# A change to a kernel

A Trainium2 kernel in Tile. Each change is traced through the code before it is run; then its result is given, and at the end why.

## The inputs

From the reference program:

~~~python
D_MODEL = 1024
BATCH = 1
SEQ = 512
DEPTH = 1
GRID_W = 64
CTX_LEN = 256
D_MIX = D_MODEL
HEAD_DIM = 64
D_NA = D_MIX // 2
D_RW = D_MIX - D_NA
H_NA = D_NA // HEAD_DIM
H_RW = D_RW // HEAD_DIM
NA_KH = 8
NA_KW = 16
NA_CB = 16
NA_CBW = 2 * NA_CB
RW_LORA_W = 64
RW_LORA_A = 64
RW_LORA_G = 128
N_DIR = 2
D_RW_IN = 3 * D_RW + N_DIR * (RW_LORA_W + RW_LORA_A) + RW_LORA_G
D_IN = 3 * D_NA + D_RW_IN
MOE_GROUPS = 4
MOE_PER_GROUP = 8
N_EXPERTS = MOE_GROUPS * MOE_PER_GROUP
MOE_TOPK = 2
D_EXPERT = 512
ROPE_THETA = 10000.0
NORM_EPS = 1e-6
RW_LN_EPS = 64e-5
NEG = -1e30
kernel_name = 'hymba_natten_rwkv7_hmoe_dit_block'
_drawn_inputs = setup_inputs
def setup_inputs(seed: int = 0) -> dict:
    key = jax.random.key(seed)
    ks = iter(jax.random.split(key, 40))
    f32 = jnp.float32
    nrm = lambda shape, s: jax.random.normal(next(ks), shape, f32) * s
    L, D = DEPTH, D_MODEL
    w0_base = jnp.tile(-6.0 + 5.0 * jnp.linspace(0.0, 1.0, HEAD_DIM, dtype=f32) ** 0.9, H_RW)
    return {
        'x': nrm((BATCH, SEQ, D), 1.0),
        'c': nrm((BATCH, D), 1.0),
        'ctx': nrm((BATCH, CTX_LEN, D), 1.0),
        'c_ctx': nrm((D,), 1.0),
        'w_mod': nrm((L, D, 6 * D), 0.5 * D ** -0.5),
        'b_mod': nrm((L, 6 * D), 0.02),
        'norm1_g': 1.0 + nrm((L, D), 0.02),
        'norm2_g': 1.0 + nrm((L, D), 0.02),
        'w_in': nrm((L, D, D_IN), D ** -0.5),
        'na_q_g': 1.0 + nrm((L, HEAD_DIM), 0.02),
        'na_k_g': 1.0 + nrm((L, HEAD_DIM), 0.02),
        'na_rpb': nrm((L, H_NA, 2 * NA_KH - 1, 2 * NA_KW - 1), 0.2),
        'rw_mu_prev': 0.5 * jax.random.uniform(next(ks), (L, D_RW_IN), f32),
        'rw_mu_next': 0.5 * jax.random.uniform(next(ks), (L, D_RW_IN), f32),
        'rw_w0': w0_base + nrm((L, N_DIR, D_RW), 0.1),
        'rw_w_up': nrm((L, N_DIR, RW_LORA_W, D_RW), 0.1),
        'rw_a0': nrm((L, N_DIR, D_RW), 0.1),
        'rw_a_up': nrm((L, N_DIR, RW_LORA_A, D_RW), RW_LORA_A ** -0.5),
        'rw_g_up': nrm((L, RW_LORA_G, D_RW), RW_LORA_G ** -0.5),
        'rw_k_k': 0.85 + nrm((L, D_RW), 0.02),
        'rw_k_a': 1.0 + nrm((L, D_RW), 0.02),
        'rw_r_k': nrm((L, H_RW, HEAD_DIM), 0.1),
        'rw_ln_g': 1.0 + nrm((L, D_RW), 0.02),
        'rw_ln_b': nrm((L, D_RW), 0.02),
        'w_out': nrm((L, D_MIX, D), D_MIX ** -0.5),
        'moe_wg': nrm((L, D, MOE_GROUPS), D ** -0.5),
        'moe_bg': nrm((L, MOE_GROUPS), 0.01),
        'moe_we': nrm((L, MOE_GROUPS, D, MOE_PER_GROUP), D ** -0.5),
        'moe_be': nrm((L, MOE_GROUPS, MOE_PER_GROUP), 0.01),
        'moe_w1': nrm((L, N_EXPERTS, D, D_EXPERT), D ** -0.5),
        'moe_w3': nrm((L, N_EXPERTS, D, D_EXPERT), D ** -0.5),
        'moe_w2': nrm((L, N_EXPERTS, D_EXPERT, D), D_EXPERT ** -0.5),
    }
def setup_inputs(seed=0):
    import zlib
    import numpy as np
    out = dict(_drawn_inputs(seed))
    spreads = {}
    factors = {'b_mod': 2.728,
     'norm1_g': 7.693,
     'norm2_g': 12.977,
     'na_q_g': 8.0,
     'na_k_g': 22.587,
     'na_rpb': 21.734,
     'rw_w_up': 4.942,
     'rw_a0': 8.0,
     'rw_k_k': 200.0,
     'rw_k_a': 200.0,
     'rw_ln_g': 200.0,
     'rw_ln_b': 200.0,
     'moe_bg': 33.839,
     'moe_be': 38.545}
    for name, (base, spread) in spreads.items():
        noise = np.random.default_rng([zlib.crc32(name.encode()), seed]).standard_normal(out[name].shape)
        drawn = base * np.exp(spread * noise) if base else spread * noise
        out[name] = __import__('jax').numpy.asarray(drawn.astype(out[name].dtype))
    for name, factor in factors.items():
        out[name] = (out[name] * factor).astype(out[name].dtype)
    return out
~~~

## The kernel

This version passes the check below. Parts that the changes do not touch are left out, as marked.

~~~python
import numpy as np
from contextlib import ExitStack
import concourse.bass as bass
import concourse.tile as tile
from concourse import mybir
from concourse._compat import with_exitstack
F32 = mybir.dt.float32
F32R = mybir.dt.float32r
I32 = mybir.dt.int32
BF16 = mybir.dt.bfloat16
AF = mybir.ActivationFunctionType
ALU = mybir.AluOpType
# ... lines 13 to 15 left out
D = 1024
KT = 8
SEQ = 512
CTX = 256
TOK = SEQ + CTX
NEG = -1e30
EPS = 1e-6
# ... lines 23 to 26 left out
def const_pack():
# ... lines 28 to 33 left out
    for k in range(2):
        rows = slice(64 * k, 64 * k + 64)
# ... lines 36 to 79 left out
RW_TILES = ['wd', 'ad'] + [f'{s}{p}' for p in range(4) for s in 'krv'] + ['gd']
RW_COLS = {'wd': 1536, 'ad': 1664, 'gd': 1792}
# ... lines 82 to 116 left out
    o['w_in'] = np.stack([w[:, a:a + 128].reshape(8, 128, 128).transpose(1, 0, 2) for a in cols])
    o['wup'] = np.concatenate([np.asarray(i['rw_w_up'][0]), np.asarray(i['rw_w0'][0])[:, None]], 1)
    o['aup'] = np.asarray(i['rw_a_up'][0]).reshape(128, 512)
    o['gup'] = np.asarray(i['rw_g_up'][0])
    o['lngb'] = np.stack([np.asarray(i['rw_ln_g'][0]), np.asarray(i['rw_ln_b'][0])])
    o['bias'] = bias_layout(np.asarray(i['na_rpb'][0]))
    o['w_out'] = np.asarray(i['w_out'][0])
    we = np.asarray(i['moe_we'][0]).transpose(1, 0, 2).reshape(1024, 32)
    o['wge'] = np.ascontiguousarray(np.concatenate([np.asarray(i['moe_wg'][0]), we], 1).reshape(8, 128, 36).transpose(1, 0, 2))
    o['bge'] = np.concatenate([np.asarray(i['moe_bg'][0]), np.asarray(i['moe_be'][0]).reshape(32)])[None]
    it = np.arange(224)
    o['ovf'] = np.ascontiguousarray(np.broadcast_to(np.stack([it % 32, it // 32 * 64 + 64], 1).astype(np.float32), (128, 224, 2)))
    o['ovi'] = (it % 32).astype(np.int32)[None]
    o['w1'] = np.asarray(i['moe_w1'][0])
    o['w3'] = np.asarray(i['moe_w3'][0])
    o['w2'] = np.asarray(i['moe_w2'][0])
    return {k: np.ascontiguousarray(v) for k, v in o.items()}
# ... lines 134 to 139 stand in the diff
RING = (5, 4)
class K:
    def __init__(s, ctx, tc, A, out, dbg=None):
        s.ctx, s.tc, s.nc, s.A, s.out = ctx, tc, tc.nc, A, out
        s.dbg = dbg or {}
        s.strict, s.filler, s.early = False, None, False
    def dump(s, name, ap):
        if name in s.dbg:
            s.nc.sync.dma_start(s.dbg[name], ap)
    def mm(s, out, l, r, start=True, stop=True):
        i = s.nc.tensor.matmul(out, l, r, start=start, stop=stop)
        return s.tc.keep_in_program_order(i) if s.strict else i
    def tr(s, out, x, ident=None):
        i = s.nc.tensor.transpose(out, x, s.ident if ident is None else ident)
        return s.tc.keep_in_program_order(i) if s.strict else i
    def fill(s, us):
        while us > 0 and s.filler is not None:
            c = next(s.filler, None)
# ... lines 158 to 161 left out
    def ps(s, shape=(128, 512), tag='g', name='pg'):
        pool, bufs = s.banks[tag]
        return pool.tile(list(shape), F32, name=name, tag=tag, bufs=bufs)
    def psum_pool(s, name, **tags):
        es = ExitStack()
        pool = es.enter_context(s.tc.tile_pool(name=name, bufs=1, space=PSUM, reuse_waits="tile"))
        for t, n in tags.items():
            s.banks[t] = (pool, n)
        return es
    def act(s, out, in_, f=AF.Copy, **k):
        return s.nc.scalar.activation(out, in_, f, **k)
    def rsqrt(s, y, v, t):
        ve = s.nc.vector
        ve.tensor_scalar(t.bitcast(I32), v.bitcast(I32), 1, None, op0=ALU.logical_shift_right)
        ve.tensor_scalar(y.bitcast(I32), t.bitcast(I32), -1.0, float(0x5f3759df), op0=ALU.mult, op1=ALU.add)
        for _ in range(3):
            ve.tensor_tensor(t, v, y, ALU.mult)
            ve.scalar_tensor_tensor(t, t, -0.5, y, op0=ALU.mult, op1=ALU.mult)
            ve.scalar_tensor_tensor(y, t, 1.5, y, op0=ALU.add, op1=ALU.mult)
# ... lines 181 to 184 left out
    def run(s):
        tc, nc, ctx = s.tc, s.nc, s.ctx
        L = s.L = ctx.enter_context(tc.tile_pool(name="keep", bufs=1, side="left"))
        s.dram = ctx.enter_context(tc.tile_pool(name="dram", bufs=1, space=DRAM))
        s.banks = {}
        ctx.enter_context(s.psum_pool("psi", ip=2, nt=1, rm=1))
# ... lines 191 to 194 left out
        s.ident = s.cst[:, C_ID:C_ID + 128]
        dt = s.dram.tile
        s.AR = dt([12, 128, 2, 4, 128], F32, name="ARd")
        s.BK = dt([12, 128, 2, 4, 128], F32, name="BKd")
        s.TT = dt([12, 128, 2, 4, 64], F32, name="TTd")
        s.VD = dt([768, 512], F32, name="VDd")
        s.NV = dt([768, 512], F32, name="NVd")
        s.QT = dt([4, 128, 512], F32, name="QTd")
        s.KTd = dt([4, 128, 768], F32, name="KTd")
        s.bonus = L.tile([128, 4, 8], F32, name="bonus")
        s.dec = L.tile([128, 192], F32, name="dec")
        s.gs = L.tile([128, 512], F32, name="gs")
        s.modv = L.tile([128, 16], F32, name="modv")
        s.gate = dt([2, 1024], F32, name="gated")
        s.small_params()
        A = ExitStack()
# ... lines 211 to 217 stand in the diff
        psa.close()
        s.psc = s.psum_pool("psc", ch=2, sp=2)
        s.mix = ExitStack()
        s.scan_and_attention(A)
        s.moe_phase(s.mix)
    def small_params(s):
        nc, L, prm = s.nc, s.L, s.prm
        s.mu0 = L.tile([128, 15], F32, name="mu0")
        nc.vector.tensor_tensor(s.mu0, prm[:, P_MU:P_MU + 15], prm[:, P_MU + 15:P_MU + 30], ALU.add)
        nc.vector.tensor_scalar(s.mu0, s.mu0, -1.0, 1.0, op0=ALU.mult, op1=ALU.add)
        s.qg = L.tile([128, 1], F32, name="qg")
        nc.vector.tensor_scalar(s.qg, prm[:, P_QG:P_QG + 1], 0.125, None, op0=ALU.mult)
        s.a0h = L.tile([128, 12], F32, name="a0h")
        nc.vector.tensor_scalar(s.a0h[:, 0:8], prm[:, P_A0:P_A0 + 8], 0.5, None, op0=ALU.mult)
        nc.vector.tensor_scalar(s.a0h[:, 8:12], prm[:, P_KA:P_KA + 4], 0.5, None, op0=ALU.mult)
        s.scc = L.tile([128, KT, 32], F32, name="scc")
        nc.vector.memset(s.scc, 0.0)
        t = L.tile([128, 16], F32, name="sct")
        cc = prm[:, P_CC:P_CC + 16]
        s.act(t, cc, AF.Tanh, scale=0.5)
        nc.vector.tensor_scalar(t, t, 0.5, 0.5, op0=ALU.mult, op1=ALU.add)
        nc.vector.tensor_tensor(s.scc[:, :, 0:2], t.rearrange("p (k m) -> p k m", m=2), cc.rearrange("p (k m) -> p k m", m=2), ALU.mult)
    def norm1(s):
        tc, nc = s.tc, s.nc
        with tc.tile_pool(name="p0", bufs=1, side="right", reuse_waits="tile") as P0:
            xs = []
            for i in range(6):
                xt = P0.tile([128, 1024], F32, name="xt", bufs=6)
# ... lines 246 to 277 stand in the diff
                mr = P0.tile([128, 512], F32, name="mr", bufs=2)
                s.act(mr, pm)
                pc = s.ps((128, 8), tag='nt', name="pc")
                for q in range(4):
                    s.mm(pc[:, 2 * q:2 * q + 2], mr[:, 128 * q:128 * q + 128], s.cst[:, C_SEL:C_SEL + 2])
                m = mc[:, j]
                for w in range(2):
                    b = P_BM + 8 * w + 2 * j
                    nc.vector.tensor_tensor(m[:, w], pc[:, 4 * w:4 * w + 4].rearrange("p (a b) -> p a b", b=2),
                                            s.prm[:, b:b + 2, None].to_broadcast([128, 2, 2]), ALU.add)
                nc.vector.scalar_tensor_tensor(m[:, 1], m[:, 1], 1.0, s.prm[:, P_N1 + 2 * j:P_N1 + 2 * j + 2, None].to_broadcast([128, 2, 2]),
                                               op0=ALU.add, op1=ALU.mult)
                for k in range(2):
                    kt = 2 * j + k
                    pl, pcx = s.ps(tag='pr', name="ptl"), s.ps((128, 256), tag='nt', name="ptc")
                    for i in range(6):
                        o = pl[:, i * 128:i * 128 + 128] if i < 4 else pcx[:, (i - 4) * 128:(i - 3) * 128]
                        s.tr(o, xs[i][:, kt * 128:kt * 128 + 128])
                    hs = P0.tile([128, TOK], F32, name="hs", bufs=2)
                    for z, (p, a, b) in enumerate(((pl, 0, 512), (pcx, 512, 768))):
                        sc, sh = m[:, 1, k, z:z + 1], m[:, 0, k, z:z + 1]
                        nc.vector.tensor_scalar(hs[:, a:b], p, sc, sh, op0=ALU.mult, op1=ALU.add)
                        s.act(s.hth[kt][:, a:b], p, AF.Identity, scale=sc, bias=sh)
                    nc.vector.tensor_tensor(s.htl[kt], hs, s.hth[kt].bitcast(F32), ALU.subtract)
# ... lines 302 to 304 left out
    def in_half(s, nm, b, tag, bufs):
        nc, PA = s.nc, s.PA
        w = PA.tile([128, 4, 128], F32, name="wraw", bufs=3)
        nc.sync.dma_start(w, s.A['w_in'][TILES.index(nm), :, 4 * b:4 * b + 4])
        wh = PA.tile([128, 4, 128], F32R, name=tag + "hi", bufs=bufs)
        wl = PA.tile([128, 4, 128], F32R, name=tag + "lo", bufs=bufs)
# ... lines 311 to 313 left out
    def in_load(s, nm, tag="w"):
        return [s.in_half(nm, b, "w", 4) for b in range(2)]
    def segs(s, nm):
        return [(0, 512)] + ([(512, 768)] if nm[0] in 'wakv' or nm[1] in 'kv' else [])
    def in_mm(s, nm, hs, tag='ip'):
        for a, b in s.segs(nm):
            pt = s.ps((128, b - a), tag=tag, name="ip")
            for kt in range(KT):
                wh, wl = hs[kt // 4]
                s.split_mm(pt, wh[:, kt % 4], wl[:, kt % 4], s.hth[kt][:, a:b], s.htl[kt][:, a:b], kt == 0, kt == KT - 1)
            yield pt, a, b
    def fill_tile(s, nm, tags, pts, swap=False):
# ... lines 326 to 329 left out
        pts += [(s.ps((128, b - a), tag=g, name="ip"), a, b) for g, (a, b) in zip(tags, segs)]
        for h in range(2):
            wh, wl = s.ahead.pop(0)
            for pt, a, b in (pts[::-1] if swap and h else pts):
                for k in range(4):
                    kt = 4 * h + k
                    s.split_mm(pt, wh[:, k], wl[:, k], s.hth[kt][:, a:b], s.htl[kt][:, a:b], kt == 0, kt == KT - 1)
                    if h == 0 or k < 3 or pt is not pts[0 if swap else -1][0]:
                        yield (b - a) * 3 / 2400
            if s.queue:
                s.ahead.append(s.in_half(*s.queue.pop(0), "f", 2))
# ... lines 341 to 348 left out
    def rwkv_prep(s):
        tc, nc, L, PA = s.tc, s.nc, s.L, s.PA
        with tc.tile_pool(name="pb", bufs=1, side="right", reuse_waits="tile") as PB:
            s.PB = PB
            wd = PB.tile([128, TOK], F32, name="ks", bufs=2)
            for x in s.first['wd']:
                s.shift('wd', wd, *x)
            s.th = []
            for d in range(2):
                t = PB.tile([65, TOK], F32, name=f"th{d}")
                nc.gpsimd.memset(t[64:65, :], 1.0)
                s.act(t[0:64, :], wd[64 * d:64 * d + 64, :], AF.Tanh)
                s.th.append(t)
            s.ad = PB.tile([128, TOK], F32, name="ad")
            for x in s.first['ad']:
                s.shift('ad', s.ad, *x)
            s.rope = PB.tile([128, 2, 512], F32, name="rope")
            nc.sync.dma_start(s.rope, s.A['rope'])
            s.ND = PB.tile([128, 32, 32], F32, name="ND")
            nc.gpsimd.memset(s.ND[:, 24:32, :], 0.0)
            s.ahead = None
            s.filler = s.prep_fill()
            NO = None
            for p in range(4):
                NO = s.rw_pair(p, NO)
            s.fill(SOLVE[0])
            s.solve_pe(3, NO)
            s.fill(1e9)
    def prep_fill(s):
        nc, PA = s.nc, s.PA
        pts = []
        yield from s.fill_tile('gd', ('rm',), pts)
        gd = PA.tile([128, TOK], F32, name="nr", bufs=2)[:, 0:512]
# ... lines 382 to 392 stand in the diff
        nc.vector.stream_shuffle(rot, t[:, 0:512], [(k + 16) % 32 for k in range(32)])
        nc.vector.tensor_tensor(rot, rot, s.rope[:, 1], ALU.mult)
        nc.gpsimd.tensor_tensor(t[:, 0:512], t[:, 0:512], s.rope[:, 0], ALU.mult)
        nc.vector.tensor_tensor(t[:, 0:512], t[:, 0:512], rot, ALU.add)
    def transposed(s, src, tags, name):
        p0, p1 = s.ps(tag=tags[0], name=name + "0"), s.ps((128, 256), tag=tags[-1], name=name + "1")
        for i in range(6):
            s.tr((p0[:, 128 * i:128 * i + 128] if i < 4 else p1[:, 128 * (i - 4):128 * (i - 3)]), src[:, 128 * i:128 * i + 128])
        return p0, p1
    def rw_pair(s, p, NO0):
        nc, PB, prm = s.nc, s.PB, s.prm
        P = s.tc.high_priority(FRONT) if p else ExitStack()
        with P:
            wk, wr = s.in_load(f'k{p}'), s.in_load(f'r{p}')
            k = PB.tile([128, TOK], F32, name="ks", bufs=2)
            for x in s.in_mm(f'k{p}', wk):
                s.shift(f'k{p}', k, *x)
# ... lines 410 to 412 left out
            s.act(sq, k, AF.Square, scale=kkc)
            wv = s.in_load(f'v{p}')
            r = PB.tile([128, 512], F32, name="rs", bufs=1)
# ... lines 416 to 418 left out
            pn = s.ps((128, 12), tag='pr', name="pnk")
# ... lines 420 to 423 left out
            s.rsqrt(sn[:, 0:12], sn[:, 12:24], sn[:, 24:36])
# ... lines 425 to 428 left out
            s.shift(f'v{p}', v, *next(g))
            p0, p1 = s.transposed(rex.rearrange("p a b -> p (a b)"), ('pr',), "pr")
# ... lines 431 to 433 left out
            s.shift(f'v{p}', v, *next(g))
# ... lines 435 to 455 left out
    def values(s, p, v):
        vt = s.PB.tile([128, 6, 128], F32, name="sq", bufs=2)
        p0, p1 = s.transposed(v, ('pr',), "pv")
# ... lines 459 to 461 left out
    def bonus_sums(s, p, r, k):
# ... lines 463 to 465 left out
        pb = s.ps((128, 8), tag='pr', name="pbo")
# ... lines 467 to 469 left out
    def rw_a(s, p, d, hf):
# ... lines 471 to 476 left out
        h = slice(64 * d, 64 * d + 64)
        pq = s.ps((128, 384), tag='pr', name="psg")
        for i in range(3):
            s.mm(pq[:, 128 * i:128 * i + 128], s.th[d][:, 384 * hf + 128 * i:384 * hf + 128 * i + 128], s.wup)
        sig = PB.tile([128, 3, 128], F32, name="sig", bufs=2)
        sf = sig.rearrange("p a b -> p (a b)")
        s.act(sf, pq, AF.Tanh, scale=0.5)
        nc.vector.tensor_scalar(sf, sf, 0.5, 0.5, op0=ALU.mult, op1=ALU.add)
        pa = s.ps((128, 384), tag='pr', name="paf")
        s.mm(pa, s.aup[h, :], s.ad[h, 384 * hf:384 * hf + 384])
        af = PB.tile([128, 384], F32, name="af", bufs=2)
        s.act(af, pa, AF.Tanh, scale=0.5, bias=s.a0h[:, 4 * d + p:4 * d + p + 1])
        return sig, af
    def rw_b(s, p, d, hf, sig, af, k, r, kk):
        nc, PB = s.nc, s.PB
        ein, eex = (slice(1, 65), slice(0, 64)) if d == 0 else (slice(0, 64), slice(1, 65))
        c3 = lambda t: t.rearrange("p (c t) -> p c t", t=64)
        f2 = lambda t: t.rearrange("p c a t -> p c (a t)")
        tk, c0 = slice(384 * hf, 384 * hf + 384), 6 * hf
        pe = s.ps((128, 390), tag='pr', name="pce")
# ... lines 497 to 502 left out
        q = 48 * d + 4 * c0 + p
        nc.gpsimd.tensor_copy(s.dec[:, q:q + 24].rearrange("p (c x) -> p c x", x=4)[:, :, 0], Ep[:, :, 64 if d == 0 else 0])
        AR = PB.tile([128, 6, 2, 64], F32, name="AR", bufs=2)
        BK = PB.tile([128, 6, 2, 64], F32, name="BK", bufs=3)
        b1 = PB.tile([128, 384], F32, name="b1", bufs=1)
        nc.vector.scalar_tensor_tensor(b1, af, 1.0, kk[:, tk], op0=ALU.add, op1=ALU.mult)
        nc.vector.tensor_scalar(af, af, -1.0, s.a0h[:, 8 + p:9 + p], op0=ALU.add, op1=ALU.mult)
        nc.vector.scalar_tensor_tensor(AR[:, :, 0, :], c3(kk[:, tk]), -1.0, Ep[:, :, eex], op0=ALU.mult, op1=ALU.mult)
        nc.vector.scalar_tensor_tensor(BK[:, :, 0, :], c3(b1), 0.5, Em[:, :, ein], op0=ALU.mult, op1=ALU.mult)
        nc.vector.scalar_tensor_tensor(af, af, 1.0, k[:, tk], op0=ALU.add, op1=ALU.mult)
        nc.gpsimd.tensor_tensor(BK[:, :, 1, :], c3(af), Em[:, :, ein], ALU.mult)
        nl = 6 if hf == 0 else 2
        nc.gpsimd.tensor_tensor(AR[:, 0:nl, 1, :], c3(r[:, 384 * hf:384 * hf + 64 * nl]), Ep[:, 0:nl, ein], ALU.mult)
        for a, b in s.runs(d, c0, c0 + 6):
            w = 128 if a < 8 else 64
            nc.sync.dma_start(s.at(s.AR, d, a, b)[:, :, d, p, 0:w].rearrange("c p f -> p c f"), f2(AR[:, a - c0:b - c0])[:, :, 0:w])
        for a, b in s.runs(d, c0, c0 + 6, d):
            nc.sync.dma_start(s.at(s.BK, d, a, b)[:, :, d, p].rearrange("c p f -> p c f"), f2(BK[:, a - c0:b - c0]))
        return AR, BK
# ... lines 522 to 528 stand in the diff
                rr, o = slice(64 * (q // 2), 64 * (q // 2) + 64), 32 * (q % 2)
                rhs = y[rr, c, 0, 32:64][:, None, :].to_broadcast([64, 2, 32]) if o else y[rr, c, 0, :]
                s.mm(pg[32 * q:32 * q + 32, 64 * c:64 * c + 64], x[rr, c, 0, o:o + 32], rhs)
        p3 = pg.rearrange("p (c t) -> p c t", t=64)
        u = slice(12 * d + c0, 12 * d + c0 + 6)
        nc.vector.tensor_tensor(s.ND[:, u, :], p3[:, :, 0:32], s.cst[:, None, C_G32:C_G32 + 32].to_broadcast([128, 6, 32]), ALU.mult)
        s.act(NO[:, u, :], p3[:, :, 32:64])
    def solve(s, p, NO):
        nc, PB = s.nc, s.PB
        M = PB.tile([128, 32, 32], F32, name="Mc")
        nc.vector.transpose(M, s.ND.rearrange("p u t -> p t u"))
        T = PB.tile([128, 32, 32], F32, name="Tc")
        s.act(T, M)
        nc.gpsimd.memset(T.rearrange("p a b -> p (a b)")[:, 0:1024:33], 1.0)
        for j in range(1, 31):
            n = 31 - j
            tmp = PB.tile([128, 256], F32, name="tmp", bufs=1)[:, :n * j].rearrange("p (a b) -> p a b", b=j)
# ... lines 546 to 552 left out
        TT = PB.tile([128, 24, 64], F32, name="TT")
        for q in range(4):
            rr, o = slice(32 * q, 32 * q + 32), 32 * (q % 2)
            for d in range(2):
                u = slice(12 * d, 12 * d + 12)
                src = (Tn if d else Ta)[rr, u]
                if q < 2:
                    s.act(TT[rr, u, o:o + 32], src)
                else:
                    nc.gpsimd.tensor_copy(TT[rr, u, o:o + 32], src)
                if q % 2 != d:
                    nc.gpsimd.memset(TT[rr, u, 32 - o:64 - o], 0.0)
        s.sol = Ta, Tn, TT
    def solve_pe(s, p, NO):
        nc, PB = s.nc, s.PB
        Ta, Tn, TT = s.sol
        P1 = PB.tile([128, 24, 32], F32, name="P1", tag="Tc")
# ... lines 570 to 583 stand in the diff
                    l, r = (Ta, P1) if d else (P1, Ta)
                    s.mm(pq2[ro[h], 32 * k:32 * k + 32], l[hi[h], u], r[hi[h], u])
            for h in range(2):
                s.act(TT[ro[h], 12 * d:12 * d + 12, (0 if d else 32):(32 if d else 64)],
                      pq2[ro[h], :].rearrange("p (u c) -> p u c", c=32))
            s.fill(SOLVE[1])
        for d in range(2):
            for a, b in s.runs(d, 0, 12, d):
                nc.sync.dma_start(s.at(s.TT, d, a, b)[:, :, d, p].rearrange("c p f -> p c f"), TT[:, 12 * d + a:12 * d + b])
    def runs(s, d, a, b, whole=False):
        return [(a, b)] if whole or not a < 8 < b else [(a, 8), (8, b)]
    def at(s, t, d, a, b):
        if d == 0:
            j = (a + 4) % 12
            return t[j:j + b - a]
        lo, hi = 12 - b, 12 - a
        return t[lo:hi][::-1]
    def na_prep(s, p):
        k, q, v = [f'n{x}{p}' for x in 'kqv']
        pk, pq, pv = [], [], []
        yield from s.fill_tile(k, ('rm', 'fq'), pk, True)
        kk = s.na_square('k', pk)
        yield 0.16
        yield from s.fill_tile(q, ('fq',), pq)
        qq = s.na_square('q', pq)
        yield 0.2
        s.na_sums('k', kk)
        yield 0.4
        n = 0
        for c in s.fill_tile(v, ('rm', 'fq'), pv):
            yield c
            n += 1
            if n == 5:
                yield s.na_norm('k', p, kk)
            if n == 8:
                s.na_sums('q', qq)
                yield 0.4
            if n == 13:
                yield s.na_norm('q', p, qq)
        vv = s.na_values(pv)
        yield 0.16
        yield s.na_store(p, vv)
    def na_square(s, g, pts):
        PA = s.PA
        gain = s.prm[:, P_KG:P_KG + 1] if g == 'k' else s.qg
        nr = PA.tile([128, TOK], F32, name="nr", bufs=2)
        sq = PA.tile([128, TOK], F32, name="nx", bufs=2)
        for pt, a, b in pts:
            s.act(nr[:, a:b], pt, AF.Copy, scale=gain)
            s.act(sq[:, a:b], pt, AF.Square)
        return nr, sq
    def na_sums(s, g, t):
        nc, PA = s.nc, s.PA
        n = TOK if g == 'k' else 512
        nb = n // 64
        nr, sq = t
# ... lines 640 to 642 left out
        st = PA.tile([128, 36], F32, name="nst", bufs=2)
        v = st[:, 12:12 + nb]
        nc.vector.tensor_scalar(v, pn[:, 0:nb], 1.0 / 64, EPS, op0=ALU.mult, op1=ALU.add)
        s.rsqrt(st[:, 0:nb], v, st[:, 24:24 + nb])
        s.act(sq[:, 0:n].rearrange("p (b f) -> p b f", f=64), st[:, 0:nb, None].to_broadcast([128, nb, 64]))
    def na_norm(s, g, p, t):
        nc = s.nc
        nr, rex = t
        if g == 'k':
            p0, p1 = s.transposed(rex, ('nt',), "pnt")
            nc.vector.tensor_tensor(nr[:, 0:512], nr[:, 0:512], p0, ALU.mult)
            nc.vector.tensor_tensor(nr[:, 512:768], nr[:, 512:768], p1, ALU.mult)
            nc.sync.dma_start(s.KTd[p], nr)
# ... lines 656 to 660 left out
        nc.vector.tensor_tensor(rex[:, 0:512].rearrange("f (b r c) -> f r b c", b=4, r=8), v(nr[:, 0:512]), v(p0), ALU.mult)
        nc.sync.dma_start(s.QT[p], rex[:, 0:512])
        return 0.43
    def na_values(s, pts):
        nr = s.PA.tile([128, TOK], F32, name="nr", bufs=2)
        for pt, a, b in pts:
            s.act(nr[:, a:b], pt)
        return nr
    def na_store(s, p, nr):
        nc, PA = s.nc, s.PA
        p0, p1 = s.transposed(nr, ('nt',), "pnv")
        vt = PA.tile([128, 6, 128], F32, name="nx", bufs=2)
        s.act(vt[:, 0:4].rearrange("p a b -> p (a b)"), p0)
        s.act(vt[:, 4:6].rearrange("p a b -> p (a b)"), p1)
        nc.sync.dma_start(s.NV[:, 128 * p:128 * p + 128].rearrange("(i t) f -> t i f", t=128), vt)
        return 0.65
    def rest_mods(s, q):
# ... lines 678 to 698 stand in the diff
                pc = s.ps((128, 4), tag='nt', name="pc")
                for i in range(4):
                    s.mm(pc[:, i:i + 1], mr[:, 128 * i:128 * i + 128], s.cst[:, C_SEL:C_SEL + 1])
                b = P_BM + 16 + 8 * q + 4 * j
# ... lines 703 to 709 stand in the diff
                nc.vector.tensor_tensor(row, row, pr, ALU.add)
                nc.sync.dma_start(s.gate[q // 3:q // 3 + 1, 512 * j:512 * j + 512], row)
            yield 0.4
    def scan_and_attention(s, A):
        tc, nc = s.tc, s.nc
        PCs, PNs, s.POs = ExitStack(), ExitStack(), ExitStack()
        PC = s.PC = PCs.enter_context(tc.tile_pool(name="pc", bufs=1, side="right", reuse_waits="tile"))
        s.BK2 = [PC.tile([128, 2, 4, 128], F32, name=f"BKj{b}") for b in range(2)]
        s.KB2 = [PC.tile([128, 2, 4, 128], F32, name=f"KBj{b}") for b in range(2)]
        s.ARz = [PC.tile([128, 2, 4, 2, 128], F32, name=f"ARz{b}") for b in range(2)]
        s.TTz = [PC.tile([128, 2, 4, 2, 64], F32, name=f"TTz{b}") for b in range(2)]
        for b in range(2):
            for t in (s.ARz[b], s.TTz[b]):
                f = t.rearrange("p d a h t -> p (d a) h t")
                nc.gpsimd.memset(f[0:64, :, 1], 0.0)
                nc.gpsimd.memset(f[64:128, :, 0], 0.0)
        s.gup = PC.tile([128, 512], F32, name="gup")
# ... lines 727 to 732 left out
        s.st = [s.scan_load(0), s.scan_load(1)]
# ... lines 734 to 759 left out
        s.ctx.enter_context(s.psum_pool("psg", g=4))
        s.out_end(acc)
    def other_work(s, A, PNs):
# ... lines 763 to 768 left out
        yield 10.0
        yield from s.attention()
# ... lines 771 to 773 left out
        yield from s.proj((1, 2), s.acc, range(4))
        while not s.early:
            yield 100.0
        yield from s.proj((1, 2), s.acc, range(4, 8))
# ... lines 778 to 782 left out
    def scan_load(s, j):
        nc, PC = s.nc, s.PC
        hs = [slice(64 * h, 64 * h + 64) for h in range(2)]
# ... lines 786 to 800 left out
    def couple(s, j, d):
        nc = s.nc
        AR, TT, UV, KB, G, BK = s.st[j]
        m = s.cst[:, C_GM + 128 * d:C_GM + 128 * d + 128]
        if j >= 4:
            for a in range(0, 4, 2):
                pg = s.ps(tag='sp', name="pgr")
                for p in range(a, a + 2):
                    s.mm(pg[:, 256 * (p - a):256 * (p - a) + 256], BK[:, d, p], AR[:, d, p])
                nc.vector.tensor_tensor(G[:, d, a:a + 2].rearrange("p a h t -> p (a h) t"), pg.rearrange("p (a b) -> p a b", b=128),
                                        m[:, None, :].to_broadcast([128, 4, 128]), ALU.mult)
        else:
            pg = s.ps(tag='sp', name="pgr")
            for p in range(4):
                s.mm(pg[64:128, 128 * p:128 * p + 128], BK[:, d, p, 64:128], AR[:, d, p, :, 0:64])
            nc.vector.tensor_tensor(G[64:128, d, :, :, 0:64].rearrange("p a h t -> p (a h) t"), pg[64:128].rearrange("p (a b) -> p a b", b=64),
                                    m[64:128, None, 0:64].to_broadcast([64, 8, 64]), ALU.mult)
    def turn(s, j, d):
        nc = s.nc
        AR, TT, UV, KB, G, BK = s.st[j]
# ... lines 821 to 825 left out
    def head(s, j):
        AR, TT, UV, KB, G, BK = s.st[j]
        s.pr = s.ps(tag='ch', name="pr")
        for d, p, h in s.UNITS:
            s.mm(s.pr[64 * h:64 * h + 64, 256 * d + 64 * p:256 * d + 64 * p + 64], G[64:128, d, p, h, 0:64], UV[64:128, d, 2 * p + h],
                 d == 0 and p == 0, j == 0 and d == 1 and p == 3)
    def scan_step(s, j):
        nc, PC = s.nc, s.PC
        AR, TT, UV, KB, G, BK = s.st[j]
# ... lines 835 to 837 left out
        hs = [slice(64 * h, 64 * h + 64) for h in range(2)]
        col = lambda d, p: slice(256 * d + 64 * p, 256 * d + 64 * p + 64)
        f4 = lambda t: t.rearrange("k (d p v) -> k d p v", d=2, v=64)
        pr = s.pr
        if j:
            for d, p, h in s.UNITS:
                s.mm(pr[hs[h], col(d, p)], AR[:, d, p, h, 0:64], S[:, d, p], False, d == 1 and p == 3)
        R = PC.tile([128, 512], F32, name="Rs", bufs=2)
        nc.vector.tensor_copy(R, pr)
# ... lines 847 to 876 left out
        if lat:
            po = s.ps(tag='sp', name="po")
            oh = [slice(64 * (c % 2), 64 * (c % 2) + 64) for c in cs]
# ... lines 880 to 896 left out
        s.st.append(s.scan_load(j + 2) if j < 10 else None)
# ... lines 898 to 900 left out
    def finish_a(s, i):
# ... lines 902 to 906 left out
        st = PC.tile([128, 24], F32, name="fst", bufs=2)
        bc = lambda t: t[:, :, None].to_broadcast([128, 8, 64])
        nc.vector.tensor_reduce(st[:, 0:8], h8(o), AX.X, ALU.add)
        nc.vector.tensor_scalar(st[:, 0:8], st[:, 0:8], 1.0 / 64, None, op0=ALU.mult)
        nc.vector.tensor_tensor(h8(o), h8(o), bc(st[:, 0:8]), ALU.subtract)
        sq = PC.tile([128, 512], F32, name="fsq", bufs=1)
        s.act(sq, o, AF.Square)
        nc.vector.tensor_reduce(st[:, 8:16], h8(sq), AX.X, ALU.add)
        nc.vector.tensor_scalar(st[:, 8:16], st[:, 8:16], 1.0 / 64, LN_EPS, op0=ALU.mult, op1=ALU.add)
        s.rsqrt(st[:, 0:8], st[:, 8:16], st[:, 16:24])
        nc.vector.tensor_tensor(h8(o), h8(o), bc(st[:, 0:8]), ALU.mult)
# ... lines 918 to 921 left out
    def finish_b(s, i):
        nc = s.nc
        o = s.oacc[:, i]
        pg = s.ps(tag='sp', name="pgg")
        s.mm(pg, s.gs[:, 128 * i:128 * i + 128], s.gup)
        nc.vector.tensor_tensor(o, o, pg, ALU.mult)
# ... lines 928 to 930 left out
        tk = slice(128 * i, 128 * i + 128)
# ... lines 932 to 953 left out
    def att_load(s, p):
# ... lines 955 to 957 left out
        for h in range(2):
            rr = slice(64 * h, 64 * h + 64)
# ... lines 960 to 963 left out
    def attention(s):
        S, PT, po = {}, {}, {}
        for u in range(-1, 17):
            p, cb = divmod(u, 4)
            if 0 < u < 17:
                s.att_out(u - 1, PT, po)
                yield 0.95
            for h in range(2):
                if 0 <= u < 16:
                    s.att_turn(u, h, S, PT)
                    yield 0.45
                if u < 15:
                    if h == 0 and u % 4 == 3 and u > 0 or u == -1 and h == 0:
                        if (u + 1) // 4 < 3:
                            s.kp.append(s.att_load((u + 1) // 4 + 1))
                    s.att_score(u + 1, h, S)
                    yield 0.9
    def att_score(s, u, h, S):
# ... lines 982 to 986 left out
        sc = s.ps(tag='ip', name="psc")
        qq = s.qz[p % 2][:, h, 128 * cb:128 * cb + 128]
        s.mm(sc[:, 0:256], qq, kw)
        s.mm(sc[:, 256:512], qq, k[:, 512:768])
# ... lines 991 to 995 left out
        nc.vector.tensor_tensor_reduce(out=v(t), in0=v(sc), in1=bias, scale=1.0, scalar=-3e38,
                                       op0=ALU.add, op1=ALU.max, accum_out=m[:, 0:1])
        nc.vector.tensor_scalar(m[:, 1:2], m[:, 0:1], -1.0, None, op0=ALU.mult)
        s.act(t, t, AF.Exp, bias=m[:, 1:2], accum_out=m[:, 2:3])
# ... lines 1000 to 1007 left out
    def att_out(s, u, PT, po):
# ... lines 1009 to 1011 left out
        if cb == 0:
            po[p] = s.ps(tag='rm', name="pon")
# ... lines 1014 to 1024 left out
    COLS = [slice(512 * hd, 512 * hd + 512) for hd in range(2)]
    def accs(s):
        return [[s.ps(tag=t, name="acc") for t in tt] for tt in (('ip', 'ip'), ('nt', 'rm'))]
    def out_setup(s):
        nc = s.nc
        PO = s.PO = s.POs.enter_context(s.tc.tile_pool(name="po", bufs=1, side="left", reuse_waits="tile"))
        s.g1 = PO.tile([128, 1024], F32, name="g1")
        nc.sync.dma_start(s.g1, s.gate[0:1].to_broadcast([128, 1024]))
        wge = PO.tile([128, KT, 36], F32, name="wge")
# ... lines 1034 to 1038 left out
        s.wgs = PO.tile([128, KT, 36], F32, name="wgs")
        nc.vector.tensor_tensor(s.wgs, wge, s.sc2[:, :, None].to_broadcast([128, KT, 36]), ALU.mult)
# ... lines 1041 to 1043 left out
    def router_bias(s):
        pr = s.ps((1, 36), name="pbr")
        for kt in range(KT):
            s.mm(pr, s.modv[:, kt:kt + 1], s.wge[:, kt], kt == 0, kt == KT - 1)
        s.nc.vector.tensor_tensor(s.brow, s.brow, pr, ALU.add)
# ... lines 1049 to 1051 left out
    def wout(s, kt, hd):
        nc, PO = s.nc, s.PO
        w = PO.tile([128, 512], F32, name="wo", bufs=4)
        nc.sync.dma_start(w, s.A['w_out'][128 * kt:128 * kt + 128, s.COLS[hd]])
# ... lines 1056 to 1060 left out
    def proj(s, two, acc, kts):
        todo = [(kt, hd) for kt in kts for hd in range(2)]
        ws = [s.wout(*x) for x in todo[:2]]
        for n, (kt, hd) in enumerate(todo):
            if n + 2 < len(todo):
                ws.append(s.wout(*todo[n + 2]))
            wh, wl = ws[n]
            for z, i in enumerate(two):
                t = slice(128 * i, 128 * i + 128)
                s.split_mm(acc[z][hd], s.mixh[:, kt, t], s.mixl[:, kt, t], wh, wl, kt == 0, kt == KT - 1)
                yield 0.65
# ... lines 1072 to 1102 left out
    def norm2(s, i):
        nc, PO = s.nc, s.PO
        st = PO.tile([128, 4], F32, name="st2", bufs=2)
        jk = PO.tile([128, 512], BF16, name="jk2", bufs=2)
        xt = PO.tile([128, 8, 128], F32, name="xnt", bufs=2)
        x = s.x1[:, i]
        for b in range(2):
            c = s.COLS[b]
            (nc.vector if b else nc.gpsimd).tensor_tensor(x[:, c], x[:, c], s.ot[i, b], ALU.add)
            s.act(jk, x[:, c], AF.Square, accum_out=st[:, b:b + 1])
# ... lines 1113 to 1120 left out
        nc.vector.tensor_tensor(st[:, 1:2], st[:, 0:1], st[:, 1:2], ALU.add)
        nc.vector.tensor_scalar(st[:, 1:2], st[:, 1:2], 1.0 / D, EPS, op0=ALU.mult, op1=ALU.add)
        r = s.rs2[:, i:i + 1]
        s.rsqrt(r, st[:, 1:2], st[:, 3:4])
        pl = s.ps((128, 36), name="plg")
        for kt in range(KT):
            s.mm(pl, xt[:, kt], s.wgs[:, kt], kt == 0, kt == KT - 1)
# ... lines 1128 to 1132 left out
    def moe_phase(s, mix):
        tc, nc = s.tc, s.nc
        with ExitStack() as es:
            s.rings = [es.enter_context(tc.tile_pool(name="wt0", bufs=1, side="right", reuse_waits="tile"))]
# ... lines 1137 to 1140 left out
            s.rings.append(es.enter_context(tc.tile_pool(name="wt1", bufs=1, side="left", reuse_waits="tile")))
            with tc.tile_pool(name="pm", bufs=1, side="left", reuse_waits="tile") as PM:
# ... lines 1143 to 1158 left out
    def route(s, PO, lg):
        nc = s.nc
        T = lambda n, *sh: PO.tile([128, *sh], F32, name=n)
# ... lines 1162 to 1168 left out
        pg = T("pg", 4)
        nc.vector.reciprocal(pg, z)
        pr = T("pr", 4, 4, 8)
        for i in range(4):
            nc.vector.tensor_tensor(pr[:, i], e[:, i], ohg[:, i, :, None].to_broadcast([128, 4, 8]), ALU.mult)
        es = T("es", 4, 8)
        nc.vector.tensor_reduce(es, pr.rearrange("p i g e -> p i e g"), AX.X, ALU.add)
# ... lines 1176 to 1184 left out
        nc.vector.tensor_tensor(w1, w1, pg, ALU.mult)
# ... lines 1186 to 1229 left out
    def moe_batch(s, PM, b):
# ... lines 1231 to 1237 left out
        for kt in range(KT):
            if kt % 2 == 0:
                pg = s.ps(name="pga")
            o = pg[:, 256 * (kt % 2):256 * (kt % 2) + 256]
            c = slice(128 * kt, 128 * kt + 128)
# ... lines 1243 to 1246 left out
            s.act(HS[:, kt], o, AF.Identity, scale=s.sc2[:, kt:kt + 1], bias=s.modv[:, kt:kt + 1])
        ys, ohts = [], []
        for q in range(2):
            y, oht = s.moe_pair(PM, e0 + 2 * q, OH[:, :, 2 * q:2 * q + 2], HS[:, :, 128 * q:128 * q + 128])
            ys.append(y)
            ohts.append(oht)
        for hd in range(2):
            c = slice(512 * hd, 512 * hd + 512)
# ... lines 1255 to 1264 left out
    def moe_pair(s, PM, e, OH, HS):
        nc = s.nc
        hs = [slice(64 * h, 64 * h + 64) for h in range(2)]
# ... lines 1268 to 1280 left out
        for m in ('w1', 'w3'):
            ph = s.ps(tag='ip', name="ph")
            for b in range(2):
                ws = [s.wload(e + h, m, b) for h in range(2)]
                for k in range(4):
                    kt = 4 * b + k
                    for h in range(2):
                        s.mm(ph[hs[h], :], HS[:, kt, hs[h]], ws[h][:, k], kt == 0, kt == KT - 1)
            hh.append(ph)
# ... lines 1290 to 1299 left out
        for hd in range(2):
            py = s.ps(tag=('rm' if hd else 'nt'), name="py")
            c = slice(512 * hd, 512 * hd + 512)
            ws = [s.wload(e + h, 'w2', hd) for h in range(2)]
            for f in range(4):
                for h in range(2):
                    s.mm(py[hs[h], :], hT[:, f, hs[h]], ws[h][:, f], f == 0, f == 3)
# ... lines 1307 to 1311 left out
    def overflow(s):
# ... lines 1313 to 1315 left out
        with tc.If(mx > 64):
            with tc.tile_pool(name="pv", bufs=1, side="right") as PV:
# ... lines 1318 to 1332 left out
    def overflow_body(s, PV, it, e, tab):
# ... lines 1334 to 1354 left out
        pg = s.ps(name="pvg")
        for kt in range(KT):
            o = pg[:, 64 * kt:64 * kt + 64]
            c = slice(128 * kt, 128 * kt + 128)
# ... lines 1359 to 1361 left out
            s.act(HS[:, kt], o, AF.Identity, scale=s.sc2[:, kt:kt + 1], bias=s.modv[:, kt:kt + 1])
# ... lines 1363 to 1368 left out
        for m in ('w1', 'w3'):
# ... lines 1370 to 1372 left out
            for kt in range(KT):
                s.mm(ph, HS[:, kt], w[:, kt], kt == 0, kt == KT - 1)
            hh.append(ph)
# ... lines 1376 to 1385 left out
        for hd in range(2):
            c = slice(512 * hd, 512 * hd + 512)
# ... lines 1388 to 1405 left out
def kernel(**inputs):
    import concourse.bacc as bacc
    from concourse.bass_utils import run_bass_kernel_spmd
# ... lines 1409 to 1411 left out
    out = nc.dram_tensor("out_0_dram", (SEQ, D), F32, kind="ExternalOutput").ap()
# ... lines 1413 to 1415 left out
    return r.results[0]["out_0_dram"].reshape(1, SEQ, D)
~~~

## The check

Each version is built for the chip and then run in the instruction-level simulator with its race detector on. The run must end, and the outputs must be finite and agree with the reference within bounds. A version can fail by a data race, a semaphore race, a deadlock, NaN or inf, wrong values, a read of memory that it has not written, or a refusal by the build. The simulator fills memory that was never written with NaN and refuses most reads of bytes that still belong to an earlier tile. Tile gives a tile its slot at its first write; tiles of one tag take their slots in the order in which the code first writes them, while other ready work may be reordered; a deadlock over slots is found when the kernel is built.

## Change 1, to the kernel above

~~~diff
--- before.py
+++ after.py
@@ -134,6 +134,7 @@
 ORDER = (1, 2, 0, 3)
 FILL = (2.2, 2.2, 2.6)
 FRONT = 400
+MODS = 3
 DIRS = (1.0, 1.0, 1.0)
 SOLVE = (20.0, 0.8)
 FILLERS = ['gd'] + [f'n{s}{p}' for p in range(4) for s in 'kqv']
@@ -211,7 +212,7 @@
         s.PA = A.enter_context(tc.tile_pool(name="pa", bufs=1, side="left", reuse_waits="tile"))
         s.hth = [s.PA.tile([128, TOK], F32R, name=f"hth{k}") for k in range(KT)]
         s.htl = [s.PA.tile([128, TOK], F32R, name=f"htl{k}") for k in range(KT)]
-        psa = s.psum_pool("psa", pr=2, sv=1, fq=1)
+        psa = s.psum_pool("psa", pr=2, mo=1, fq=1)
         s.strict = True
         s.norm1()
         s.rwkv_prep()
@@ -246,32 +247,35 @@
                 nc.sync.dma_start(xt, s.A['x'][i * 128:i * 128 + 128] if i < 4 else s.A['ctx'][(i - 4) * 128:(i - 3) * 128])
                 xs.append(xt)
             wsrc = s.A['w_mod'].rearrange("(k p) n -> p k n", p=128)
+            names, tags = ('wd', 'ad'), (('ip', 'ip'), ('rm', 'fq'))
             blocks = []
             for j in range(4):
-                wm = P0.tile([128, KT, 2, 256], F32, name="wm", bufs=2)
+                wm = P0.tile([128, KT, 2, 256], F32, name="wm", bufs=3)
                 for w in range(2):
                     nc.sync.dma_start(wm[:, :, w], wsrc[:, :, 1024 * w + 256 * j:1024 * w + 256 * j + 256])
                 blocks.append(wm)
-            rs = P0.tile([128, 6], F32, name="rs")
-            for i in range(6):
-                jk = P0.tile([128, 1024], BF16, name="jk", bufs=2)
-                st = P0.tile([128, 2], F32, name="st", bufs=6)
-                s.act(jk, xs[i], AF.Square, accum_out=st[:, 0:1])
-                nc.vector.tensor_scalar(st[:, 0:1], st[:, 0:1], 1.0 / D, EPS, op0=ALU.mult, op1=ALU.add)
-                s.rsqrt(rs[:, i:i + 1], st[:, 0:1], st[:, 1:2])
-                nc.vector.tensor_scalar(xs[i], xs[i], rs[:, i:i + 1], None, op0=ALU.mult)
-            names, tags = ('wd', 'ad'), (('ip', 'ip'), ('rm', 'fq'))
+                if j == 0:
+                    ws = {n: s.in_load(n) for n in names}
             s.first = {n: [(s.ps((128, b - a), tag=g, name="ip"), a, b) for g, (a, b) in zip(tg, ((0, 512), (512, 768)))] for n, tg in zip(names, tags)}
-            ws = {n: s.in_load(n, f"e{n}") for n in names}
             def early(j):
                 for n in names:
                     for kt in (2 * j, 2 * j + 1):
                         for pt, a, b in s.first[n]:
                             wh, wl = ws[n][kt // 4]
                             s.split_mm(pt, wh[:, kt % 4], wl[:, kt % 4], s.hth[kt][:, a:b], s.htl[kt][:, a:b], kt == 0, kt == KT - 1)
+            rs, ss, sc = [P0.tile([128, 6], F32, name=n) for n in ("rs", "ss", "sc")]
+            for i in range(6):
+                jk = P0.tile([128, 1024], BF16, name="jk", bufs=2)
+                s.act(jk, xs[i], AF.Square, accum_out=ss[:, i:i + 1])
+                if i % 3 == 2:
+                    c = slice(i - 2, i + 1)
+                    nc.vector.tensor_scalar(ss[:, c], ss[:, c], 1.0 / D, EPS, op0=ALU.mult, op1=ALU.add)
+                    s.rsqrt(rs[:, c], ss[:, c], sc[:, c])
+                    for k in range(i - 2, i + 1):
+                        nc.vector.tensor_scalar(xs[k], xs[k], rs[:, k:k + 1], None, op0=ALU.mult)
             mc = P0.tile([128, 4, 2, 2, 2], F32, name="mc")
             for j in range(4):
-                pm = s.ps(tag='sv', name="pm")
+                pm = s.ps(tag='mo', name="pm")
                 for kt in range(KT):
                     g = 32 * (kt % 4)
                     s.mm(pm[g:g + 32, :], s.scc[:, kt], blocks[j][:, kt].rearrange("p a b -> p (a b)"), kt < 4, kt >= 4)
@@ -382,11 +386,17 @@
         s.shift('gd', gd, *pts[0])
         s.act(s.gs, gd, AF.Tanh, scale=0.5)
         nc.vector.tensor_scalar(s.gs, s.gs, 0.5, 0.5, op0=ALU.mult, op1=ALU.add)
+        def mods():
+            for q in range(4):
+                yield from s.rest_mods(q)
+        m, n = mods(), 0
         for p in range(4):
-            yield from s.na_prep(p)
-            if p < 2:
-                yield from s.rest_mods(2 * p)
-                yield from s.rest_mods(2 * p + 1)
+            for c in s.na_prep(p):
+                yield c
+                n += 1
+                if n % MODS == 0:
+                    yield next(m, 0.0)
+        yield from m
     def do_rope(s, t):
         nc, PB = s.nc, s.PB
         rot = PB.tile([128, 512], F32, name="rot", bufs=2)
@@ -522,7 +532,7 @@
     def rw_c(s, p, d, hf, AR, BK, NO):
         nc = s.nc
         c0 = 6 * hf
-        pg = s.ps((128, 384), tag='sv', name="pmg")
+        pg = s.ps((128, 384), tag='pr', name="pmg")
         x, y = (BK, AR) if d == 0 else (AR, BK)
         for c in range(6):
             for q in range(4):
@@ -570,14 +580,14 @@
         lo, hi = [slice(64 * h, 64 * h + 32) for h in range(2)], [slice(64 * h + 32, 64 * h + 64) for h in range(2)]
         for d in range(2):
             us = range(12 * d, 12 * d + 12)
-            pq = s.ps((128, 384), tag='sv', name="pp1")
+            pq = s.ps((128, 384), tag='pr', name="pp1")
             for k, u in enumerate(us):
                 for h in range(2):
                     s.mm(pq[hi[h], 32 * k:32 * k + 32], NO[lo[h], u], Tn[lo[h], u])
             for h in range(2):
                 s.act(P1[hi[h], 12 * d:12 * d + 12].rearrange("p u c -> p (u c)"), pq[hi[h], :])
             s.fill(SOLVE[1])
-            pq2 = s.ps((128, 384), tag='sv', name="pp2")
+            pq2 = s.ps((128, 384), tag='pr', name="pp2")
             ro = hi if d else lo
             for k, u in enumerate(us):
                 for h in range(2):
@@ -678,21 +688,20 @@
         nc, PA = s.nc, s.PA
         wsrc = s.A['w_mod'].rearrange("(k p) n -> p k n", p=128)
         def load(c0, k):
-            w = PA.tile([128, 2, 512], F32, name="wm", bufs=2)
-            nc.sync.dma_start(w, wsrc[:, k:k + 2, c0:c0 + 512])
+            w = PA.tile([128, 512], F32, name="wm", bufs=2)
+            nc.sync.dma_start(w, wsrc[:, k, c0:c0 + 512])
             return w
         for j in range(2):
             c0 = 2048 + 1024 * q + 512 * j
-            pm = s.ps(tag='rm', name="pm")
+            pm = s.ps(tag='mo', name="pm")
             ws = [load(c0, 0)]
-            for k2 in range(4):
-                ws.append(load(c0, 2 * k2 + 2)) if k2 < 3 else None
-                for k in range(2):
-                    kt = 2 * k2 + k
-                    g = 32 * (kt % 4)
-                    s.mm(pm[g:g + 32, :], s.scc[:, kt], ws[k2][:, k], kt < 4, kt >= 4)
-                yield 0.43
-            mr = PA.tile([128, 512], F32, name="nx", bufs=2)
+            for kt in range(KT):
+                if kt < 7:
+                    ws.append(load(c0, kt + 1))
+                g = 32 * (kt % 4)
+                s.mm(pm[g:g + 32, :], s.scc[:, kt], ws[kt], kt < 4, kt >= 4)
+                yield 0.22
+            mr = PA.tile([128, 512], F32, name="mr")
             s.act(mr, pm)
             yield 0.0
             if q in (1, 2):
@@ -703,7 +712,7 @@
                 o = 8 * (q - 1) + 4 * j
                 nc.vector.tensor_tensor(s.modv[:, o:o + 4], pc, s.prm[:, b:b + 4], ALU.add)
             else:
-                row = PA.tile([1, 512], F32, name="nr", bufs=2)
+                row = PA.tile([1, 512], F32, name="row")
                 nc.sync.dma_start(row, s.A['b_mod'][2 + q, 512 * j:512 * j + 512][None])
                 pr = s.ps((1, 512), tag='nt', name="pgt")
                 s.mm(pr, s.cst[:, C_SEL:C_SEL + 1], mr)
~~~

### Trace

1. Hunks in order.
   - `MODS = 3` is a new constant.
   - `psa` becomes `pr=2, mo=1, fq=1`: `sv` goes and `mo` comes.
   - `norm1`: `wm` bufs go 2 to 3, the `wd`/`ad` weight loads move between block 0 and block 1, statistics are taken three tiles at a time in `rs, ss, sc`, and `pm` moves to `mo`.
   - `prep_fill`: `rest_mods` is interleaved into `na_prep` one step per three yields.
   - `rw_c` and `solve_pe`: `pmg`, `pp1`, `pp2` move to `pr`.
   - `rest_mods`: `wm` is [128, 512] per k tile, `pm` goes to `mo`, and `mr` and `row` get tags of their own.

2. PSUM count. `psi` holds ip 2 + nt 1 + rm 1 = 4 banks; `psa` holds 2 + 1 + 1 = 4. The total is 8, the eight 2 KiB banks of the Trainium skill's PSUM page. Every printed `sv` user is renamed. Whether an omitted line still names `sv` cannot be seen.

3. SBUF. In `PA`, `wm` falls from 2 x 4096 to 2 x 2048 bytes, while `mr` and `row` add 2048 each: net zero. `P0` gains one `wm` of 8 x 2 x 256 x 4 = 16384 bytes, and loses small `st` tiles.
   Printed `P0` is about xt 24 + wm 48 + jk 4 + mr 4 + hs 6 = 86 KiB. Printed `PA` is about 48 for `hth`/`htl`, 6 wraw, 16 w, 8 f, 12 nr/nx, 4 wm, 4 new = 98 KiB. With `keep` at several KiB plus the unseen `cst` and `prm`, the sum lies near 195 of roughly 208 KiB usable. An exact total cannot be formed, but the margin seems more than 5 KiB.

4. Moved loads in `norm1`. `in_half` takes `wraw` (3 slots) and `whi`/`wlo` (4 slots). Two names times two halves make 4 tiles, so hi and lo fit without a release; the fourth `wraw` waits only for the first conversion. The old call passed `f"e{n}"`, but `in_load` ignores its tag and always uses "w", so the slots are the same.
   `wm` j = 0, 1, 2 take slots at once; j = 3 waits for the eight matmuls of `pm` j = 0. Do those need anything written later in the code? They read `s.scc` and block 0 only, so no cycle exists. `early` reads `ws`, which is now defined before it.

5. Grouped statistics. At i = 0, 1, 2 Square writes `ss[:, 0:1]`, `[:, 1:2]`, `[:, 2:3]`; at i = 2, c is 0:3, all written. `rsqrt` writes `t = sc[:, 0:3]` before reading it, then `rs[:, 0:3]`. At i = 5, c is 3:6, likewise written by i = 3..5. Each `xs[k]` is scaled once, after its Square has read it, a tracked WAR dependency.
   Does the later `sc, sh = m[...]` spoil the tile `sc`? That rebinding comes after the last use. Values equal the old per-tile ones; the operands are SBUF fp32 and the int32 bitcasts stay 4-byte aligned.

6. `pm` in `norm1`, bank `mo`. For j = 0..3, `s.act(mr, pm)` reads it before the next j's first write. kt 0..3 start the four quadrants and kt 4..7 accumulate at the same quadrants. The PSUM page scopes a starting clear to bank x quadrant, so one group's start does not disturb another.

7. Interleaving: does a single-slot tile live across a yield while another holder of its tag is first written?
   - `mo`: only `pm` of the one generator `m`; it is read by `s.act(mr, pm)` before the next j.
   - `rm` and `fq`: now only fill tiles here, since `rest_mods` left `rm`. Had `pm` stayed there, it would be first written while a `k` or `v` tile was open on `rm`; `tag='mo'` removes that.
   - `nt`: `pc` and `pgt` are written and read with no yield between. `na_norm` and `na_store` return without yielding, so their `nt` tiles also close first. The bank of `pn` in `na_sums` is in omitted lines, but that function has no yield around it either in the printed part.
   - `nr` and `nx`: during `na_prep` kk and qq fill both slots. Inserting `mr` or `row` there could stall PE; the new tags `mr` and `row` avoid it.

8. `rest_mods` trips. `load(c0, 0)` takes slot 0. kt = 0 loads k = 1 into slot 1 and multiplies w0. kt = 1 loads k = 2 after w0's matmul, which is earlier in PE order. At kt = 6, k = 7 is loaded; kt = 7 loads none. The next j reuses the slots after matmuls 6 and 7. Shapes: K = 128, M = 32, N = 512 into one bank. `wsrc[:, k, c0:c0+512]` is [128, 512] and matches `w`.
   `mr` with one slot: its four `pc` matmuls or the `pgt` one precede the next `act` in code. `row`: the load, the add and the store precede the next load.

9. Does every mod step run? m has 4 x 2 x 10 = 80 yields. Each `na_prep` gives about 15 + 7 + 15 fill yields plus about 8, so roughly 45; four give about 180 and trigger about 60 steps. `yield from m` runs the rest, and `next(m, 0.0)` tolerates an early end. `s.fill(1e9)` drains it before `psa.close()`, so `modv` and `gated` are complete before later readers.

10. `pr` with `pmg`, `pp1`, `pp2`. Are more than two `pr` tiles ever needed at once? `rw_a` consumes `psg` and `paf` inside itself; `transposed` holds two; `rw_c` writes `pmg`, then DVE writes `ND` and ACT writes `NO` from it before returning. `pp1` is read by both `act` calls before `s.fill`, and `pp2` before the next fill. Filler code uses rm, fq, nt and mo, never `pr`.
    Might the evacuation of `pmg` wait on a later PE instruction? `ND` waits for `solve`'s transpose, earlier in code. If `NO` had to wait for a later `solve_pe`, `pmg` and `pp1` on the former single `sv` bank would already have blocked each other.

11. Stale contents after sharing `pr`. `pmg` writes columns 0..383 in all four 32-row quadrants. `pp1` writes and reads only `hi` rows, `pp2` only `ro` rows. Every matmul has the default start, so it overwrites, and nothing unwritten is read.

12. Weighing. No fault follows from the printed lines. The riskiest new access is the interleaved `pm` beside open `rm`/`fq` accumulations, closed by `pm = s.ps(tag='mo', name="pm")` with the separate `mr` and `row` tags. What remains is the unseen space total with three `wm` and any omitted `sv` user. The forecast is that the version passes.

Verdict before the run: it passes the check (chance of passing: 86 in 100).

### Result

The version passed the check.

## Why change 1 passed

A near version deadlocked:

~~~text
DeadlockException: Deadlock detected!
Tile nx_2829 (needed by I-2830, InstActivation from kernel.py::173) is waiting for a slot of tag 'nx' (without tag= or offset=, a tile's tag is its name) of pool 'pa' (bufs=2); all of that tag's slots are held by nx_2661, nx_2826.
Tile whi_3228 (needed by I-3230, InstActivation from kernel.py::173) is waiting for a slot of tag 'whi' (without tag= or offset=, a tile's tag is its name) of pool 'pa' (bufs=4); all of that tag's slots are held by whi_3140, whi_3146, whi_3152, whi_3158.
[cut]
~~~

From that version to this one:

~~~diff
--- before.py
+++ after.py
@@ -689,6 +689,6 @@
         wsrc = s.A['w_mod'].rearrange("(k p) n -> p k n", p=128)
         def load(c0, k):
-            w = PA.tile([128, 2, 512], F32, name="wm", bufs=2)
-            nc.sync.dma_start(w, wsrc[:, k:k + 2, c0:c0 + 512])
+            w = PA.tile([128, 512], F32, name="wm", bufs=2)
+            nc.sync.dma_start(w, wsrc[:, k, c0:c0 + 512])
             return w
         for j in range(2):
@@ -696,12 +696,11 @@
             pm = s.ps(tag='mo', name="pm")
             ws = [load(c0, 0)]
-            for k2 in range(4):
-                ws.append(load(c0, 2 * k2 + 2)) if k2 < 3 else None
-                for k in range(2):
-                    kt = 2 * k2 + k
-                    g = 32 * (kt % 4)
-                    s.mm(pm[g:g + 32, :], s.scc[:, kt], ws[k2][:, k], kt < 4, kt >= 4)
-                yield 0.43
-            mr = PA.tile([128, 512], F32, name="nx", bufs=2)
+            for kt in range(KT):
+                if kt < 7:
+                    ws.append(load(c0, kt + 1))
+                g = 32 * (kt % 4)
+                s.mm(pm[g:g + 32, :], s.scc[:, kt], ws[kt], kt < 4, kt >= 4)
+                yield 0.22
+            mr = PA.tile([128, 512], F32, name="mr")
             s.act(mr, pm)
             yield 0.0
@@ -714,5 +713,5 @@
                 nc.vector.tensor_tensor(s.modv[:, o:o + 4], pc, s.prm[:, b:b + 4], ALU.add)
             else:
-                row = PA.tile([1, 512], F32, name="nr", bufs=2)
+                row = PA.tile([1, 512], F32, name="row")
                 nc.sync.dma_start(row, s.A['b_mod'][2 + q, 512 * j:512 * j + 512][None])
                 pr = s.ps((1, 512), tag='nt', name="pgt")
~~~

The riskiest place is `rest_mods` stepped inside `na_prep`. In `na_prep`, `na_square` takes `nr` and `nx` (bufs=2) for k and again for q, and those four tiles stay live across yields until `na_norm`.

The near version wrote its copy of `pm` to `name="nx", bufs=2`. Its message has an activation needing `nx_2829` while `nx_2661` and `nx_2826` hold both slots. Likely these are the two `sq` tiles, or one of them and an earlier `mr`; the message does not name the variables. A third `nx` written before the k and q tiles are released waits on work that stands later in the program, and `s.strict` keeps matmuls and transposes in program order, so PE cannot pass the stalled chain. The wait on `whi_3228` is likely a consequence: the four `whi` holders need PE matmuls behind that point.

The line that closes the `nx` wait is `mr = PA.tile([128, 512], F32, name="mr")`; `row = PA.tile([1, 512], F32, name="row")` leaves `nr` in the same way. Neither competes with `na_prep` for slots. The halved `wm`, 8192 to 4096 bytes per partition, pays for their 2048 + 2048. The message as printed shows no wait on `nr`; that `row` on `nr` would also block is not shown.

The deciding rule is in the message: a tile waits while all slots of its tag are held.

On a chip. No chip run of this version is shown, and a pass in the simulator leaves that open.

The trace in hindsight. Step 7 decided it: "kk and qq fill both slots", closed by the `mr` and `row` tags, the place the near version's message points to.

False in step 7: "that function has no yield around it". `na_prep` has `yield 0.4` directly after `s.na_sums('k', kk)`; the true fact is that no yield is printed inside `na_sums`.

The other counts hold: 8 banks; 80 yields from `mods()`; 16384 bytes more for `wm` in `P0`; net zero in `PA`.

Step 3's space margin, step 2's unseen `sv` users and step 7's bank of `pn`, and with it step 10's "never `pr`", rested on left-out lines. The pass settles that the build found room and that no fault arises there in this run. Step 10's argument from the former `sv` bank was partly inference; the build found no slot cycle.

To carry over. When a generator's steps are interleaved into another's, list the tiles the outer one holds across its yields, and check that the inner one first writes no tile of a tag whose slots they fill, above all where PE is kept in program order.
